# A change to a kernel

A Trainium2 kernel in raw Bass. Each change is traced through the code before it is run; then its result is given, and at the end why.

## The inputs

From the reference program:

~~~python
D_MODEL = 1024
BATCH = 1
SEQ = 256
DEPTH = 1
D_RNN = 1024
RNN_BLOCKS = 8
RNN_BLOCK_W = D_RNN // RNN_BLOCKS
CONV_W = 4
LRU_C = 8.0
N_HEADS = 8
HEAD_DIM = 128
D_ATTN = N_HEADS * HEAD_DIM
ROT_DIM = HEAD_DIM // 4
ROPE_THETA = 500000.0
DILATED_GROUPS = ((128, 1), (512, 4), (2048, 16))
NEG_INF = -1e30
IN_WIDTHS = (D_RNN, D_RNN, D_ATTN, D_ATTN, D_ATTN, D_ATTN, D_MODEL, D_MODEL)
D_IN = sum(IN_WIDTHS)
IN_SPLITS = [int(s) for s in np.cumsum(IN_WIDTHS)[:-1]]
NORM_EPS = 1e-6
DEPTH_2 = 2
PLE_DIM = 256
D_FF = 2816
EPS = 1e-6
ROPE_THETA_2 = 10000.0
RET_THETA = 10000.0
N_NORMS = 7
A_HEADS = 4
A_DK = 128
A_DV = 128
A_CHUNK = 64
B_Q_HEADS = 8
B_KV_HEADS = 2
B_HEAD_DIM = 64
B_WINDOW = 128
B_BLOCK = 128
C_HEADS = 4
C_DK = 256
C_DV = 512
C_CHUNK = 128
N_EVEN = (DEPTH_2 + 1) // 2
N_ODD = DEPTH_2 // 2
A_KW = A_HEADS * A_DK
A_VW = A_HEADS * A_DV
B_QW = B_Q_HEADS * B_HEAD_DIM
B_KW = B_KV_HEADS * B_HEAD_DIM
EVEN_IN = 2 * A_KW + 2 * A_VW + B_QW + 2 * B_KW
def setup_inputs(seed=0):
    out = dict(first_inputs(seed))
    for name, value in second_inputs(seed + 1).items():
        if name != "x":
            out[name + "_2"] = value
    return out
def setup_inputs(seed=0):
    import zlib
    import numpy as np
    out = dict(_drawn_inputs(seed))
    spreads = {}
    factors = {'g_norm': 8.0,
     'b_mod': 4.484,
     'b_gate': 27.388,
     'conv_b': 7.419,
     'b_a': 63.762,
     'b_x': 50.495,
     'hgrn_lb_2': 6.031}
    for name, (base, spread) in spreads.items():
        noise = np.random.default_rng([zlib.crc32(name.encode()), seed]).standard_normal(out[name].shape)
        drawn = base * np.exp(spread * noise) if base else spread * noise
        out[name] = __import__('jax').numpy.asarray(drawn.astype(out[name].dtype))
    for name, factor in factors.items():
        out[name] = (out[name] * factor).astype(out[name].dtype)
    return out
~~~

## The kernel

This version passes the check below. Parts that the changes do not touch are left out, as marked.

~~~python
import math
from contextlib import ExitStack
import numpy as np
import concourse.bass as bass
from concourse import mybir
from concourse.alu_op_type import AluOpType as ALU
F32 = mybir.dt.float32
F32R = mybir.dt.float32r
I32 = mybir.dt.int32
ACT = mybir.ActivationFunctionType
AX_X = mybir.AxisListType.X
P = 128
SEQ, D = 256, 1024
TOK = SEQ // P
KC = D // P
UNIT = 2048
RING = 4
BANK = 512
EPS = 1e-6
NEG = -1e30
HEADS, HD = 8, 128
ROT1 = HD // 4
CONV_W = 4
# ... lines 24 to 31 left out
B_HEADS, B_HD, B_KV = 8, 64, 2
C_HEADS, C_DK, C_DV = 4, 256, 512
FREQ1, FREQB, FREQC = ROT1 // 2, B_HD // 2, C_DK // 2
FREQS = FREQ1 + FREQB + FREQC
# ... lines 36 to 38 left out
N_MOD1, N_MOD2 = 8, 4
U_IN, U_OUT = 32, 12
U_GATE = 20
# ... lines 42 to 50 left out
SLOTS = 8 * 11
HEAD_SLOT = 38
CONV = ((11, 12, 13), (51, 52, 53))
GATE_R, GATE_I, DECAY, GATED = (17, 57), (20, 59), (20, 60), (21, 61)
# ... lines 55 to 63 stand in the diff
SWA_MIXES = (15, 17, 20, 22)
ODD_Q, ODD_K, ODD_G0, ODD_G1, ODD_V0, ODD_V1, ODD_O0, ODD_O1 = range(8)
# ... lines 66 to 69 left out
COL, _at = {}, 0
for _name, _n in (("c", 8), ("g_norm", 8), ("b_mod", 16), ("conv_w", 32), ("conv_b", 8), ("b_a", 8),
                  ("b_x", 8), ("lam", 8), ("lb", 8)):
    COL[_name] = _at
    _at += _n
N_COLS = _at
SETUP = N_COLS + 8 + FREQS + P
def build(nc, io):
    with ExitStack() as ctx:
        def sem(name):
            return ctx.enter_context(nc.semaphore(name))
        base = [(nc.sbuf_usable_end - nc.sbuf_bytes_remaining + 31) // 32 * 32]
        def placed(name, shape, dtype, at):
            return nc.alloc_sbuf_tensor_at(name, shape, dtype, offset=at)
        def sb(name, shape, dtype=F32):
            at = base[0]
# ... lines 86 to 88 left out
        raw = sb("raw", [P, RING, UNIT])
        whi = sb("whi", [P, RING, UNIT], F32R)
        wlo = sb("wlo", [P, RING, UNIT], F32R)
        mod_raw = placed("mod_raw", [P, N_MOD1, UNIT], F32, base[0] - 8 * RING * UNIT)
        h = sb("h", [P, TOK, D])
        xn = sb("xn", [P, TOK, D])
        feeds = sb("feeds", [P, 2, KC, SEQ], F32R)
        feed_hi, feed_lo = feeds[:, 0, :, :], feeds[:, 1, :, :]
# ... lines 97 to 99 left out
        bgate = placed("bgate", [P, 2 * D], F32, g_at)
        sin_t = sb("sin_t", [P, TOK, FREQS])
        cos_t = sb("cos_t", [P, TOK, FREQS])
        c_act = sb("c_act", [P, KC])
        mod = sb("mod", [P, 16])
        scale_g = sb("scale_g", [P, KC])
# ... lines 106 to 117 left out
        rs = sb("rs", [P, 4])
# ... lines 119 to 131 left out
        cols, ident = setup[:, 0:N_COLS], setup[:, N_COLS + 8:SETUP - FREQS]
# ... lines 133 to 146 left out
        base[0] = pool_at
# ... lines 148 to 152 left out
        ang = placed("ang", [P, TOK, FREQS], F32, qk_at)
        trn = placed("trn", [P, TOK, FREQS], F32, qk_at + 4 * TOK * FREQS)
        red = placed("red", [P, TOK, FREQS], F32, qk_at + 8 * TOK * FREQS)
        mod_more = placed("mod_more", [P, 2, UNIT], F32, base[0] - 4 * TOK * D)
# ... lines 157 to 167 stand in the diff
        ig = sb("ig", [P, 4, SEQ])
        rope1_a = placed("rope1_a", [P, HEADS, 2, FREQ1], F32, yat_at)
        rope1_b = placed("rope1_b", [P, HEADS, 2, FREQ1], F32, yat_at + 8 * HEADS * FREQ1)
# ... lines 171 to 176 stand in the diff
        gate_part = placed("gate_part", [P, D], F32, w_ax_at)
        pt1 = sb("pt1", [P, 3 * P])
        bias1 = sb("bias1", [P, 3 * P])
        not0 = sb("not0", [P, SEQ])
        is0 = sb("is0", [P, SEQ])
        ones = sb("ones", [P, P])
        base[0] = pool_at
# ... lines 184 to 193 left out
        base[0] = pool_at
        base[0] = pool_at + 4 * TOK * D
# ... lines 196 to 225 left out
        base[0] = pool_at
# ... lines 227 to 235 left out
        acc = [ctx.enter_context(nc.psum_tensor(f"acc{t}", [P, 2 * BANK], F32)) for t in range(TOK)]
        turn = ctx.enter_context(nc.psum_tensor("turn", [P, 2, BANK], F32))
        aux = ctx.enter_context(nc.psum_tensor("aux", [P, 2, BANK], F32))
        setup_loaded = sem("setup_loaded")
        x_loaded = [sem(f"x_loaded{t}") for t in range(TOK)]
        block1_loaded = sem("block1_loaded")
        loaded = [sem(f"loaded{i}") for i in range(RING)]
# ... lines 243 to 246 left out
        hi_ready = sem("hi_ready")
        lo_ready = sem("lo_ready")
        unit_used = sem("unit_used")
# ... lines 250 to 261 stand in the diff
        turned = [sem(f"turned{i}") for i in range(2)]
        moved = [sem(f"moved{i}") for i in range(2)]
        fed_hi = sem("fed_hi")
# ... lines 265 to 270 left out
        act_step, dve_step, pool_step = sem("act_step"), sem("dve_step"), sem("pool_step")
        c_ready, first_fed = sem("c_ready"), sem("first_fed")
# ... lines 273 to 302 left out
        def lanes(t):
# ... lines 304 to 321 stand in the diff
            return [ap[:, P * i:P * i + P] for i in range(n)]
# ... lines 323 to 325 left out
        def _(act):
            n = {"u": 0, "e": [0, 0], "first": 0, "used": 0, "tb": 0, "ss": 0, "h": 0, "ple": 0, "mix": 0, "pre": 0,
                 "scaled": 0, "made": 0}
            def hi(times=1, it=None):
                for _ in range(times):
                    u = n["u"]
                    n["u"] += 1
                    if u >= U_TOTAL:
# ... lines 334 to 343 stand in the diff
                n["e"][t] += 1
                if t == 0:
                    n["first"] += 1
                    act.wait_ge(first_sums, n["first"] if it is None else it + n["first"])
                else:
                    n["used"] += units
                    act.wait_ge(unit_used, n["used"] if it is None else it * RING + n["used"])
# ... lines 351 to 362 left out
            def next_turn(it=None):
                b, k = n["tb"] % 2, n["tb"] // 2
                n["tb"] += 1
                act.wait_ge(turned[b], (0 if it is None else it) + (k + 1))
                return b
            def feed(dst, t, parts=2):
                for i in range(parts):
                    b = next_turn()
                    act.activation(dst[:, 4 * i:4 * i + 4, lanes(t)],
                                   turn[:, b, :].rearrange("p (c s) -> p c s", c=4), ACT.Copy).then_inc(fed_hi, 1)
# ... lines 373 to 375 left out
            def load_gains(dst, src, signal):
                act.dma_start(dst[:, :], src.partition_broadcast(P)).then_inc(signal, 16)
# ... lines 378 to 409 stand in the diff
                    act.activation(xn[:, t, :], acc[t][:, :], ACT.Copy).then_inc(acc_free[t], 1)
                elif g == G_V:
                    sums(t)
                    act.activation(v1[:, t, :], acc[t][:, :], ACT.Copy).then_inc(acc_free[t], 1)
                elif g in (G_XZ0, G_XZ1):
                    sums(t)
                    act.activation(xn[:, t, 0:BANK], acc[t][:, 0:BANK], ACT.Copy).then_inc(staged_act, 1)
# ... lines 417 to 420 left out
                elif g in (G_GR, G_GA):
                    sums(t)
                    act.wait_ge(acc_free[t], n["e"][t])
                    dst = sgr if g == G_GR else sga
# ... lines 425 to 461 left out
            def gates(half, which):
# ... lines 463 to 473 left out
                if which == 1:
# ... lines 475 to 478 left out
                    for c in range(4):
                        act.activation(xr[:, c, CONV_W - 1:], rg[:, c, :], ACT.Tanh,
                                       scale=sp8[:, 4 * half + c:4 * half + c + 1]).then_inc(tanh_done, 1)
            def decays(half):
                act.wait_ge(tanh_done, 4 * half + 4)
                for c in range(4):
                    act.activation(rg[:, c, :], rg[:, c, :], ACT.Exp,
                                   scale=nsp8[:, 4 * half + c:4 * half + c + 1]).then_inc(
# ... lines 487 to 498 left out
            for s in range(SLOTS + 1):
                g, j = s // 8, s % 8
                if s == SLOTS:
                    hi()
                if s == HEAD_SLOT + 2 * (HEADS - 1):
# ... lines 504 to 516 stand in the diff
                    feed(feed_hi, 0)
                if j in (5, 6, 7) or (j == 0 and 0 < s < SLOTS and g != G_GA + 1):
                    hi()
# ... lines 520 to 839 left out
            def odd():
# ... lines 841 to 866 left out
                for s in range(8 * ODD_O1 + 2):
# ... lines 868 to 883 left out
                    if s in ODD_TURNS:
                        n["tb"] += 1
                        b = next_turn()
                        act.activation((qcT if s < 15 else kcT)[:, 4:8, lanes(ODD_TURNS[s])],
                                       turn[:, b, :].rearrange("p (c s) -> p c s", c=4), ACT.Copy)\
                            .then_inc(moved[b], 1)
# ... lines 890 to 897 left out
            embedding(1)
# ... lines 899 to 926 stand in the diff
                sp.dma_start(raw[:, j, :], io["units"][N_MOD1 + U_GATE + j]).then_inc(loaded[j], 16)
            for j in range(RING):
                wait_gate_used(sp, j)
                sp.dma_start(raw[:, j, :], io["units"][raw_of(U_GATE) + j]).then_inc(loaded[j], 16)
            with sp.Fori(0, U_TOTAL // RING - U_GATE // RING - 1) as it:
                for j in range(RING):
                    wait_rest(sp, U_GATE + j, it)
                    sp.dma_start(raw[:, j, :], io["units"][bass.ds(it * RING + (raw_of(U_GATE) + RING + j), 1)][0])\
                        .then_inc(loaded[j], 16)
            for u in range(U_TOTAL // RING * RING, U_TOTAL):
                wait_rest(sp, u - RING)
                sp.dma_start(raw[:, u % RING, :], io["units"][raw_of(u)]).then_inc(loaded[u % RING], 16)
            stages = 1 + 2 * 4
            for t in range(TOK):
                for half in range(2):
                    part = slice(BANK * half, BANK * half + BANK)
# ... lines 943 to 946 left out
        def _(pool):
# ... lines 948 to 980 left out
            def rstd_heads(i, heads, width):
                n["ssm"] += 1
                pool.wait_ge(sqm_ready, n["ssm"])
                step(pool.tensor_scalar(msm[:, i, 0:heads], ssm[:, i, 0:heads], 1.0 / width, EPS,
                                        ALU.mult, ALU.add))
                pool.tensor_tensor(rsm[:, i, 0:heads], msm[:, i, 0:heads], mhalf[:, 0:heads], ALU.pow)\
                    .then_inc(rstdm_ready, 1)
            step(pool.memset(mhalf[:, :], -0.5))
# ... lines 989 to 994 stand in the diff
            for layer in range(2):
                norms()
                if layer == 0:
                    pool.wait_ge(even_loaded, 16 * 5)
                    for t in range(TOK):
                        pool.wait_ge(silu_ready, t + 1)
                        pool.tensor_tensor(sga2[:, t, :, :], sga2[:, t, :, :],
                                           onorm_a[:, :].rearrange("p (o d) -> p o d", o=1)
                                           .to_broadcast([P, A_HEADS, P]), ALU.mult).then_inc(gated, 1)
                    for t in range(TOK):
                        rstd_heads(t, A_HEADS, P)
                else:
                    pool.wait_ge(odd_loaded, 16 * 2)
                    for pair in range(2):
                        for t in range(TOK):
                            pool.wait_ge(acc_free[t], gates_at[TOK * pair + t])
                            part = sgc[:, t, 2 * pair:2 * pair + 2, :]
# ... lines 1012 to 1023 left out
        def _(dve):
# ... lines 1025 to 1027 left out
            def mark(ins):
                n["step"] += 1
                ins.then_inc(dve_step, 1)
            def settle():
                dve.wait_ge(dve_step, n["step"])
            def lo(times=1, it=None):
                for _ in range(times):
                    u = n["u"]
                    n["u"] += 1
                    if u >= U_TOTAL:
                        return
                    dve.wait_ge(hi_ready, u + 1 if it is None else it * RING + (u + 1))
                    dve.tensor_tensor(wlo[:, u % RING, :], raw[:, u % RING, :],
                                      whi[:, u % RING, :].bitcast(F32), ALU.subtract).then_inc(lo_ready, 1)
# ... lines 1042 to 1052 left out
            def next_turn(it=None):
                b, k = n["tb"] % 2, n["tb"] // 2
                n["tb"] += 1
                dve.wait_ge(turned[b], k + 1 if it is None else it + (k + 1))
                return b
# ... lines 1058 to 1071 left out
            def next_rstd():
                i = n["rs"] % 4
                n["rs"] += 1
                dve.wait_ge(rstd_ready, n["rs"])
                return rs[:, i:i + 1]
# ... lines 1077 to 1090 left out
            def add_out(t, out, next_norm):
                r = next_rstd()
                for half in range(2):
                    ins = dve.scalar_tensor_tensor(h[:, t, halves[half]], out[:, halves[half]], r, h[:, t, halves[half]],
# ... lines 1095 to 1106 left out
            def rotate(t, heads, half, table, a, b, width):
# ... lines 1108 to 1116 left out
                dve.tensor_tensor(x, a[:, :, :, :], b[:, :, :, :], ALU.add).then_inc(staged_dve, 1)
            dve.wait_ge(setup_loaded, 16)
            lam = cols[:, COL["lam"]:COL["lam"] + KC]
            mark(dve.tensor_scalar(tiny[:, 0, :], lam, -1.0, None, ALU.mult))
            settle()
# ... lines 1122 to 1194 stand in the diff
                for t in range(TOK):
                    mark(dve.tensor_scalar(ang[:, t, ROPE1], invf[:, ROPE1], pos_f[:, t:t + 1], None, ALU.mult))
                    mark(dve.tensor_scalar(ang[:, t, FREQ1:], invf[:, FREQ1:], pos_f[:, TOK + t:TOK + t + 1], None,
                                           ALU.mult))
                settle()
            def reduced(table, shift):
                two_pi, parts = 2 * math.pi, []
                rest = two_pi
                for _ in range(3):
                    scale = 2.0 ** (7 - math.floor(math.log2(rest)))
                    parts.append(math.floor(rest * scale) / scale)
                    rest -= parts[-1]
                parts.append(rest)
                big = 1.5 * 2.0 ** 23
                mark(dve.tensor_scalar(trn[:, :, :], ang[:, :, :], 1.0 / two_pi, shift, ALU.mult, ALU.add))
                settle()
                mark(dve.tensor_scalar(trn[:, :, :], trn[:, :, :], big, big, ALU.add, ALU.subtract))
                settle()
                src = ang
                for part in parts:
                    mark(dve.scalar_tensor_tensor(red[:, :, :], trn[:, :, :], -part, src[:, :, :], ALU.mult, ALU.add))
                    settle()
                    src = red
                if shift:
                    mark(dve.tensor_scalar(red[:, :, :], red[:, :, :], math.pi / 2, None, ALU.add))
# ... lines 1220 to 1225 stand in the diff
                mark(dve.tensor_scalar(z, e, 2.0, None, ALU.add))
# ... lines 1227 to 1250 left out
                dve.wait_ge(block1_loaded, 16 * 4)
                mark(dve.tensor_copy(not0[:, :], pos_row[:, :]))
                settle()
# ... lines 1254 to 1261 stand in the diff
                n["pre"] += 1
# ... lines 1263 to 1271 left out
            def block1_sums(g, t):
# ... lines 1273 to 1278 left out
                elif g in (G_GR, G_GA):
                    sums(t)
                    dve.wait_ge(scores_ready, HEADS)
                    dst, at = (sgr, 0) if g == G_GR else (sga, D)
# ... lines 1283 to 1326 left out
            def conv(half, tap):
                dve.wait_ge(conv_begun, 4 * half + 4)
                for c in range(4):
                    f = COL["conv_w"] + 8 * tap + 4 * half + c
                    ins = dve.scalar_tensor_tensor(xc[:, c, :], xr[:, c, tap:tap + SEQ], cols[:, f:f + 1],
# ... lines 1332 to 1631 left out
            def even():
# ... lines 1633 to 1777 left out
                for t in range(TOK):
                    dve.wait_ge(rstdm_ready, t + 1)
                    for a in range(A_HEADS):
                        ins = dve.scalar_tensor_tensor(ymix[:, t, P * a:P * a + P], aux[:, t, P * a:P * a + P],
# ... lines 1782 to 1801 left out
            def odd():
# ... lines 1803 to 1812 left out
                def gate_out(k):
# ... lines 1814 to 1816 left out
                    for e in range(2):
                        y = sgc[:, t, 2 * pair + e, :]
                        ins = dve.scalar_tensor_tensor(y, aux[:, e, :], rsm[:, k, e:e + 1], y, ALU.mult, ALU.mult)
# ... lines 1820 to 1860 left out
        def _(pe):
# ... lines 1862 to 1870 left out
            def rounded(out, xh, xl, wh, first):
                pe.matmul(out, xh, wh, start=first, stop=False)
                pe.matmul(out, xl, wh, start=False, stop=False)
            def wide(u, i, t, it=None):
                s, out = u % RING, acc[t][:, BANK * (i // 2):BANK * (i // 2) + BANK]
                for k in range(4):
                    c, w = 4 * (i % 2) + k, slice(BANK * k, BANK * k + BANK)
                    rounded(out, feed_hi[:, c, lanes(t)], feed_lo[:, c, lanes(t)], whi[:, s, w], c == 0)
                rest(u, t, it)
                for k in range(4):
                    c, w = 4 * (i % 2) + k, slice(BANK * k, BANK * k + BANK)
                    last = pe.matmul(out, feed_hi[:, c, lanes(t)], wlo[:, s, w], start=False, stop=c == KC - 1)
                return last
# ... lines 1884 to 1906 left out
            def unit(u, t, it=None):
                if t == 0:
                    pe.wait_ge(hi_ready, u + 1 if it is None else it * RING + (u + 1))
# ... lines 1910 to 1912 left out
            def ends(ins, t, last):
                if t == 1:
                    ins.then_inc(unit_used, 1)
                elif last:
                    ins.then_inc(first_sums, 1)
            def turns(parts, it=None):
                b, k = n["tb"] % 2, n["tb"] // 2
                n["tb"] += 1
                if k:
                    pe.wait_ge(moved[b], k if it is None else it + k)
                for i, part in enumerate(parts):
                    last = pe.transpose(turn[:, b, P * i:P * i + P], part, ident[:, :])
                last.then_inc(turned[b], 1)
# ... lines 1926 to 1954 left out
            def group_deep(count, xh, xl, chunk, first, last, hooks):
                u0 = n["u"]
                n["u"] += count
                for t in range(TOK):
                    if first:
                        ready(t)
                    for i in range(count):
                        if hooked(count, i, t) and hooks[t] is not None:
                            hooks[t]()
                        unit(u0 + i, t)
                        ins = deep(u0 + i, i, t, xh, xl, chunk + 2 * i, first and i == 0, last and i == count - 1)
# ... lines 1966 to 2024 stand in the diff
                    feed_rows(xn[:, t, :], staged_dve, "dve")
                    if g == G_K and t == 1:
                        keys_turned.append(n["tb"] // 2)
                elif g in (G_XZ0, G_XZ1):
                    n["act"] += 1
                    pe.wait_ge(staged_act, n["act"])
                    turns(chunks(xn[:, t, 0:BANK]))
                    pe.wait_ge(acc_free[t], g + 1)
                    turns(chunks(xn[:, t, BANK:D]))
                elif g == G_GA:
                    pe.wait_ge(mixed_read, HEADS)
                    feed_rows(yat[:, t, :])
                elif g == G_OR:
                    feed_rows(xn[:, t, :], staged_dve, "dve")
                elif g == G_WO:
                    feed_normed(xn[:, t, :])
# ... lines 2041 to 2070 left out
            def head_mix(i):
# ... lines 2072 to 2077 left out
                v = slice(HD * i, HD * i + HD)
                pe.matmul(aux[:, 0, 3 * P:], pt1[:, 0:P], v1[:, 0, v], start=True, stop=True)
# ... lines 2080 to 2096 stand in the diff
                    gates((GATE_R, GATE_I)[which].index(s), which)
                if k == 1 and 1 <= a <= HEADS:
                    head_mix(a - 1)
                if s == GATEB_SLOT:
                    pe.wait_ge(mixed_read, HEADS)
                    wait_gate_used(pe, N_MOD2 - 1)
                    for b in range(2):
# ... lines 2104 to 2116 stand in the diff
                        pe.wait_ge(rnn_fed, t + 1)
                    elif g > G_GA:
# ... lines 2119 to 2124 left out
            def ffn(second, layer):
# ... lines 2126 to 2131 left out
                def turned_rounded(u, half, c):
                    s = u % RING
                    for b in range(2):
                        both = acc[c][:, BANK * b:BANK * b + BANK]
                        for k in range(4):
                            kc, at = 4 * half + k, BANK * k + SEQ * b + P * c
                            pe.matmul(both, whi[:, s, at:at + P], feeds[:, :, kc, :], start=kc == 0, stop=False)
                def turned_rest(u, half, c):
                    s = u % RING
                    for b in range(2):
                        for k in range(4):
                            kc, at = 4 * half + k, BANK * k + SEQ * b + P * c
# ... lines 2144 to 2457 left out
def constants():
# ... lines 2459 to 2467 left out
    bias1 = np.where(count > 0, np.log(np.maximum(count, 1)), NEG)
# ... lines 2469 to 2479 left out
    return {"ident": np.eye(P, dtype=f32), "bias1": tiles(bias1), "bias_b": tiles(bias_b),
            "mask_a": np.ascontiguousarray(mask_a, f32), "reset_a": reset,
            "decay": np.ascontiguousarray(decay, f32), "invf": invf.astype(f32)}
def kernel(**inputs):
# ... lines 2484 to 2488 left out
    w_in = a["w_in"][0].reshape(D, 8, D)
    x_r, z_r, q, k, v, z_a, g_r, g_a = (w_in[:, i] for i in range(8))
    half = [slice(0, BANK), slice(BANK, D)]
    first = [x_r[:, half[0]], z_r[:, half[0]], q, k, v, z_a]
# ... lines 2493 to 2499 stand in the diff
    units += [deep_units(w) for w in (a["w_out_attn"][0], a["w_out_rnn"][0], a["w_o"][0])]
    kw = A_HEADS * P
    swa_q = even_in[:, 4 * kw:5 * kw].reshape(D, B_KV, B_HEADS // B_KV, B_HD).transpose(0, 2, 1, 3).reshape(D, kw)
    even_kv = even_in[:, 5 * kw:].reshape(KC, P, 256).transpose(1, 0, 2).reshape(1, P, UNIT)
# ... lines 2504 to 2518 left out
    units = np.concatenate(units)
# ... lines 2520 to 2543 left out
    io = {name: nc.dram_tensor(f"in_{name}", y.shape, mybir.dt.from_np(y.dtype), kind="ExternalInput").ap()
          for name, y in arrays.items()}
# ... lines 2546 to 2549 left out
~~~

## The check

Each version is built for the chip and then run in the instruction-level simulator with its race detector on. The run must end, and the outputs must be finite and agree with the reference within bounds. A version can fail by a data race, a semaphore race, a deadlock, NaN or inf, wrong values, a read of memory that it has not written, or a refusal by the build. The simulator fills memory that was never written with NaN and refuses most reads of bytes that still belong to an earlier tile.

## Change 1, to the kernel above

~~~diff
--- before.py
+++ after.py
@@ -55,9 +55,10 @@
 RECURRENCE, KEPT, MULT, SCAN = (25, 61), (25, 65), (27, 67), (28, 67)
 TABLES_SLOT, PARAMETERS_SLOT, COLUMNS_SLOT = 10, 12, 18
 MOD2_SLOT, MOD2_UNITS, GATEB_SLOT = 30, (33, 34, 35, 36), 74
-FIRST_ORDER = ((0, 0), (0, 1), (1, 0), (1, 1), (2, 0), (3, 0), (2, 1), (3, 1))
-MOD_PE = ((0, 2), (0,))
-MOD_DVE = ((1, 3, 4, 5, 6, 7), (1, 2, 3, 4, 5, 6, 7))
+FIRST_PARTS = KC // 2
+MOD_PE = (0, 1, 6)
+REST_POOL = (1, 3)
+FIRST_TURNS_SLOT = 8
 EVEN_TURNS = ("q0 k0 q1 k1 f0 g0 p0 p4 p1 p5 f1 g1 p2 p6 p3 p7 s0 s1 h0 h1").split()
 SWA_SCORES = (11, 13, 15, 17)
 SWA_TURNS = (14, 16, 19, 21)
@@ -157,11 +158,13 @@
         v1 = sb("v1", [P, TOK, D])
         yat_at = base[0]
         yat = sb("yat", [P, TOK, D])
-        mod_part = placed("mod_part", [P, 2 * D], F32, yat_at)
+        c_row = placed("c_row", [P, D], F32, yat_at)
+        mod_junk = placed("mod_junk", [P, D], F32, yat_at + 4 * D)
         sz_at = base[0]
         sz = sb("sz", [P, KC, SEQ])
         full = placed("full", [P, KC, SEQ], F32, sz_at)
         xr = sb("xr", [P, 4, CONV_W - 1 + SEQ])
+        xc_at = base[0]
         xc = sb("xc", [P, 4, SEQ])
         rg = sb("rg", [P, 4, SEQ])
         ig_at = base[0]
@@ -171,6 +174,7 @@
         gate_b = placed("gate_b", [P, D], F32, ig_at)
         w_ax_at = base[0]
         w_ax = sb("w_ax", [P, 2, 2, 4, P])
+        mod_late = [placed("mod_late0", [P, UNIT], F32, xc_at), placed("mod_late1", [P, UNIT], F32, w_ax_at)]
         s1_at = base[0]
         s1 = sb("s1", [P, 2, 3 * P])
         pos_row = placed("pos_row", [P, SEQ], I32, s1_at)
@@ -250,12 +254,10 @@
         mod_used = sem("mod_used")
         mod_loaded = [sem(f"mod_loaded{r}") for r in range(N_MOD1)]
         mod_columns = sem("mod_columns")
-        shift_part, scale_part = sem("shift_part"), sem("scale_part")
-        columns_read = sem("columns_read")
-        mod_summed = sem("mod_summed")
+        row_spread, row_copied = sem("row_spread"), sem("row_copied")
         mod_done = sem("mod_done")
         x_staged = [sem(f"x_staged{t}") for t in range(TOK)]
-        first_full = sem("first_full")
+        x_turned, chunk_made = sem("x_turned"), sem("chunk_made")
         first_sums = sem("first_sums")
         mix_ready = sem("mix_ready")
         acc_free = [sem(f"acc_free{t}") for t in range(TOK)]
@@ -304,18 +306,17 @@
             return slice(P * t, P * t + P)
         def wait_rest(engine, u, it=None):
             engine.wait_ge(lo_ready, u + 1 if it is None else it * RING + (u + 1))
-        def mod_source(half, r):
-            pair, part = r // 2, slice(D * (r % 2), D * (r % 2) + D)
-            if half == 0:
-                return mod_raw[:, pair, part]
-            return mod_raw[:, RING + 2 + pair, part] if pair < 2 else mod_more[:, pair - 2, part]
-        def by_kind(ap, half):
-            return ap.rearrange("p (s f) -> p s f", s=2)[:, :, 4 * half:4 * half + 4]
-        def mod_count(half, r):
-            return half * len(MOD_DVE[0]) + MOD_DVE[half].index(r) + 1
-        MODS_USED = len(MOD_DVE[0]) + len(MOD_DVE[1])
+        def mod_home(j):
+            homes = [mod_raw[:, k, :] for k in (2, 3, RING + 2, RING + 3)]
+            homes += [mod_more[:, 0, :], mod_more[:, 1, :], mod_late[0][:, :], mod_late[1][:, :]]
+            return homes[j]
+        def mod_column_out(j):
+            return acc[1][:, BANK + j:BANK + j + 1] if j < 2 else turn[:, 0, j:j + 1]
+        def first_rows_out(c):
+            bank = turn if c < KC // 2 else aux
+            return bank[:, c // 2 % 2, SEQ * (c % 2):SEQ * (c % 2) + SEQ]
         def wait_gate_used(engine, r):
-            engine.wait_ge(mod_used, MODS_USED + r + 1)
+            engine.wait_ge(mod_used, r + 1)
         def by_two(ap):
             return ap.rearrange("p (i n) -> p i n", i=2)
         def chunks(ap, n=4):
@@ -334,10 +335,9 @@
                         return
                     more = 0 if it is None else it
                     act.wait_ge(loaded[u % RING], more * 16 + 16 * (loads_of(u) // RING + 1))
-                    if u < RING:
-                        act.wait_ge(mod_columns, min(u + 1, 2))
-                        act.wait_ge(mod_used, mod_count(0, 2 * u + 1))
-                    else:
+                    if 2 <= u < RING:
+                        act.wait_ge(mod_done, u - 1)
+                    if u >= RING:
                         act.wait_ge(unit_used, more * RING + (u - RING + 1))
                     act.activation(whi[:, u % RING, :], raw[:, u % RING, :], ACT.Copy).then_inc(hi_ready, 1)
             def sums(t, units=RING, it=None):
@@ -378,32 +378,33 @@
             def first_rows():
                 act.wait_ge(rstd_ready, 1)
                 act.activation(xn[:, 0, :], h[:, 0, :], ACT.Copy, scale=rs[:, 0:1]).then_inc(x_staged[0], 1)
-            def first_feed(half, t):
-                b = next_turn()
-                act.wait_ge(mod_done, half + 1)
-                for c in range(4):
-                    f = 4 * half + c
-                    act.activation(full[:, f, lanes(t)], turn[:, b, P * c:P * c + P], ACT.Identity,
-                                   bias=mod[:, f:f + 1], scale=scale_g[:, f:f + 1])\
-                        .then_inc(moved[b] if c == 3 else first_full, 1)
-                act.wait_ge(first_full, 3 * (2 * half + t + 1))
-                act.wait_ge(moved[b], half + 1)
-                part = (slice(None), slice(4 * half, 4 * half + 4), lanes(t))
-                act.activation(feed_hi[part], full[part], ACT.Copy).then_inc(fed_hi, 1)
+            def first_feed(c):
+                act.wait_ge(mod_done, c + 1)
+                act.wait_ge(x_turned, c // 2 + 1)
+                for dst in (full, feed_hi):
+                    ins = act.activation(dst[:, c, :], first_rows_out(c), ACT.Identity,
+                                         bias=mod[:, c:c + 1], scale=scale_g[:, c:c + 1])
+                ins.then_inc(chunk_made, 1)
             act.wait_ge(setup_loaded, 16)
             act.activation(c_act[:, :], cols[:, COL["c"]:COL["c"] + KC], ACT.Silu).then_inc(c_ready, 1)
             act.wait_ge(x_loaded[0], 16)
             square_sum(h[:, 0, :], xn[:, 0, :])
-            first_rows()
             act.wait_ge(x_loaded[1], 16)
             square_sum(h[:, 1, :], xn[:, 1, :])
+            act.wait_ge(row_spread, 1)
+            act.activation(c_row[:, :], acc[1][:, :], ACT.Copy).then_inc(row_copied, 1)
+            first_rows()
             hi()
-            first_feed(0, 0)
-            first_feed(0, 1)
-            hi(2)
-            first_feed(1, 0)
+            first_feed(0)
+            first_feed(1)
             hi()
-            first_feed(1, 1)
+            first_feed(2)
+            first_feed(3)
+            hi()
+            first_feed(4)
+            hi()
+            for c in (5, 6, 7):
+                first_feed(c)
             def block1_sums(g, t):
                 if g in (G_Q, G_K):
                     sums(t)
@@ -504,13 +505,15 @@
                     head_exp(HEADS - 1)
                 if s == 8 * (G_GA + 1):
                     hi()
-                if j == 0 and s:
+                if j == 0 and s > 8:
                     block1_sums(g - 1, 1)
                 if s == SLOTS:
                     after_h()
                     pre_square(0, v1[:, 0, :])
                 if j == (4 if g else 6):
                     block1_sums(g, 0)
+                if s == 7:
+                    block1_sums(0, 1)
                 if j == 7 and g < G_WO:
                     block1_turned(g, 0)
                 if s == SLOTS - 1:
@@ -899,28 +902,27 @@
         @block.sync
         def _(sp):
             sp.dma_start(setup[:, :], io["setup"]).then_inc(setup_loaded, 16)
-            for pair in (0, 1):
-                sp.dma_start(mod_raw[:, pair, :], io["units"][pair]).then_inc(mod_loaded[pair], 16)
-            sp.dma_start(h[:, 0, :], io["x"][lanes(0), :]).then_inc(x_loaded[0], 16)
-            for pair in (2, 3):
-                sp.dma_start(mod_raw[:, pair, :], io["units"][pair]).then_inc(mod_loaded[pair], 16)
-            sp.dma_start(h[:, 1, :], io["x"][lanes(1), :]).then_inc(x_loaded[1], 16)
-            sp.dma_start(raw[:, 0, :], io["units"][N_MOD1]).then_inc(loaded[0], 16)
-            sp.dma_start(mod_raw[:, RING + 2, :], io["units"][4]).then_inc(mod_loaded[4], 16)
-            sp.dma_start(raw[:, 1, :], io["units"][N_MOD1 + 1]).then_inc(loaded[1], 16)
-            sp.dma_start(mod_raw[:, RING + 3, :], io["units"][5]).then_inc(mod_loaded[5], 16)
-            for pair in (2, 3):
-                sp.dma_start(mod_more[:, pair - 2, :], io["units"][4 + pair]).then_inc(mod_loaded[4 + pair], 16)
-            for j in (2, 3):
-                sp.dma_start(raw[:, j, :], io["units"][N_MOD1 + j]).then_inc(loaded[j], 16)
-            sp.dma_start(w_ax[:, :, :, :, :], io["w_ax"]).then_inc(block1_loaded, 16)
-            sp.dma_start(bias1[:, :], io["bias1"]).then_inc(block1_loaded, 16)
-            sp.dma_start(bgate[:, :], io["b_gate"].partition_broadcast(P)).then_inc(block1_loaded, 16)
-            sp.dma_start(pos_row[:, :], io["pos_row"].partition_broadcast(P)).then_inc(block1_loaded, 16)
-            with sp.Fori(0, U_GATE // RING - 1) as it:
+            for t in range(TOK):
+                sp.dma_start(h[:, t, :], io["x"][lanes(t), :]).then_inc(x_loaded[t], 16)
+            for kind, i in (("mod", 0), ("unit", 0), ("mod", 1), ("unit", 1), ("mod", 2), ("mod", 3), ("mod", 4),
+                            ("unit", 2), ("mod", 5), ("unit", 3), ("mod", 6), ("mod", 7)):
+                if kind == "mod":
+                    sp.dma_start(mod_home(i), io["units"][i]).then_inc(mod_loaded[i], 16)
+                else:
+                    sp.dma_start(raw[:, i, :], io["units"][N_MOD1 + i]).then_inc(loaded[i], 16)
+            for j in range(RING):
+                wait_rest(sp, j)
+                sp.dma_start(raw[:, j, :], io["units"][N_MOD1 + RING + j]).then_inc(loaded[j], 16)
+                if j == 1:
+                    sp.wait_ge(mod_done, KC)
+                    sp.dma_start(w_ax[:, :, :, :, :], io["w_ax"]).then_inc(block1_loaded, 16)
+                    sp.dma_start(bias1[:, :], io["bias1"]).then_inc(block1_loaded, 16)
+                    sp.dma_start(bgate[:, :], io["b_gate"].partition_broadcast(P)).then_inc(block1_loaded, 16)
+                    sp.dma_start(pos_row[:, :], io["pos_row"].partition_broadcast(P)).then_inc(block1_loaded, 16)
+            with sp.Fori(0, U_GATE // RING - 2) as it:
                 for j in range(RING):
-                    wait_rest(sp, j, it)
-                    sp.dma_start(raw[:, j, :], io["units"][bass.ds(it * RING + (N_MOD1 + RING + j), 1)][0])\
+                    wait_rest(sp, RING + j, it)
+                    sp.dma_start(raw[:, j, :], io["units"][bass.ds(it * RING + (N_MOD1 + 2 * RING + j), 1)][0])\
                         .then_inc(loaded[j], 16)
             for j in range(N_MOD2):
                 wait_rest(sp, U_GATE - RING + j)
@@ -989,6 +991,13 @@
             pool.memset(ones[:, :], 1.0)
             pool.memset(xr[:, :, 0:CONV_W - 1], 0.0).then_inc(pads_ready, 1)
             rstd(2)
+            for u in REST_POOL:
+                pool.wait_ge(hi_ready, u + 1)
+                pool.wait_ge(lo_ready, u)
+                if u >= 2:
+                    pool.wait_ge(mod_done, FIRST_PARTS)
+                pool.tensor_tensor(wlo[:, u, :], raw[:, u, :], whi[:, u, :].bitcast(F32), ALU.subtract)\
+                    .then_inc(lo_ready, 1)
             rstd(2)
             for t in range(TOK):
                 rstd_pre(t)
@@ -1122,73 +1131,6 @@
             dve.tensor_tensor(tiny[:, 1, :], tiny[:, 0, :], lam, ALU.max).then_inc(lam_abs, 1)
             dve.tensor_tensor(tiny[:, 9, 0:A_HEADS], cols[:, COL["lb"]:COL["lb"] + A_HEADS],
                               cols[:, COL["lb"] + A_HEADS:COL["lb"] + 2 * A_HEADS], ALU.subtract).then_inc(lam_abs, 1)
-            n["rs"] += 1
-            def mod_products(half, rows):
-                dst, kinds = mod_part[:, D * half:D * half + D], ((0, BANK), (BANK, D))
-                for r in rows:
-                    dve.wait_ge(mod_loaded[4 * half + r // 2], 16)
-                    src, c = mod_source(half, r), c_act[:, r:r + 1]
-                    if r == MOD_DVE[half][0]:
-                        dve.tensor_scalar(dst, src, c, None, ALU.mult).then_inc(mod_used, 1)
-                    elif r < KC - 1:
-                        dve.scalar_tensor_tensor(dst, src, c, dst, ALU.mult, ALU.add).then_inc(mod_used, 1)
-                    else:
-                        for (a, b), signal in zip(kinds, (shift_part, mod_used)):
-                            dve.scalar_tensor_tensor(dst[:, a:b], src[:, a:b], c, dst[:, a:b], ALU.mult, ALU.add)\
-                                .then_inc(signal, 1)
-                    if r < KC - 1:
-                        dve.wait_ge(mod_used, mod_count(half, r))
-            def mod_begun(half):
-                seen = len(MOD_PE[0]) * half
-                dve.wait_ge(mod_columns, seen + len(MOD_PE[half]))
-                before = by_kind(cols[:, COL["b_mod"]:COL["b_mod"] + 2 * KC], half)
-                for i in range(len(MOD_PE[half])):
-                    at = 2 * KC * half + KC * i
-                    ins = dve.tensor_tensor(by_kind(mod[:, :], half),
-                                            aux[:, 0, at:at + KC].rearrange("p (s f) -> p s f", s=2), before, ALU.add)
-                    before = by_kind(mod[:, :], half)
-                    if i < len(MOD_PE[half]) - 1:
-                        mark(ins)
-                        settle()
-                    else:
-                        ins.then_inc(columns_read, 1)
-                dve.wait_ge(columns_read, half + 1)
-            def mod_ended(half):
-                dve.wait_ge(mod_summed, half + 1)
-                mark(dve.tensor_tensor(by_kind(mod[:, :], half),
-                                       aux[:, 1, KC * half:KC * half + KC].rearrange("p (s f) -> p s f", s=2),
-                                       by_kind(mod[:, :], half), ALU.add))
-                settle()
-                part = slice(4 * half, 4 * half + 4)
-                dve.scalar_tensor_tensor(scale_g[:, part], mod[:, KC + 4 * half:KC + 4 * half + 4], 1.0,
-                                         cols[:, COL["g_norm"] + 4 * half:COL["g_norm"] + 4 * half + 4],
-                                         ALU.add, ALU.mult).then_inc(mod_done, 1)
-            def first_rest(half, t):
-                n["tb"] += 1
-                n["fed"] += 1
-                dve.wait_ge(fed_hi, n["fed"])
-                part = (slice(None), slice(4 * half, 4 * half + 4), lanes(t))
-                dve.tensor_tensor(feed_lo[part], full[part], feed_hi[part].bitcast(F32), ALU.subtract)\
-                    .then_inc(first_fed, 1)
-            dve.wait_ge(c_ready, 1)
-            mod_products(0, MOD_DVE[0])
-            mod_begun(0)
-            r = next_rstd()
-            dve.tensor_scalar(xn[:, 1, :], h[:, 1, :], r, None, ALU.mult).then_inc(x_staged[1], 1)
-            mod_ended(0)
-            lo()
-            first_rest(0, 0)
-            mod_products(1, MOD_DVE[1][0:1])
-            first_rest(0, 1)
-            mod_products(1, MOD_DVE[1][1:])
-            mod_begun(1)
-            lo()
-            mod_ended(1)
-            dve.wait_ge(mod_used, MODS_USED)
-            lo()
-            first_rest(1, 0)
-            lo()
-            first_rest(1, 1)
             def angles():
                 mark(dve.tensor_copy(pos_f[:, :], pos_i[:, 0:4]))
                 settle()
@@ -1220,6 +1162,53 @@
                     settle()
                 dve.tensor_scalar(table[:, :, :], red[:, :, :], 3.1415925, -3.1415925, ALU.min, ALU.max)\
                     .then_inc(angles_ready, 1)
+            def first_scales(j):
+                src = mod_home(j)
+                dve.wait_ge(mod_loaded[j], 16)
+                for kind in range(2):
+                    f = KC * kind + j
+                    before = cols[:, COL["b_mod"] + f:COL["b_mod"] + f + 1]
+                    if kind and j in MOD_PE:
+                        dve.wait_ge(mod_columns, MOD_PE.index(j) + 1)
+                        mark(dve.tensor_tensor(mod[:, f:f + 1], mod_column_out(j), before, ALU.add))
+                    else:
+                        mark(dve.tensor_tensor_reduce(mod_junk[:, :], src[:, D * kind:D * kind + D], c_row[:, :], 1.0,
+                                                      before, ALU.mult, ALU.add, mod[:, f:f + 1]))
+                settle()
+                dve.scalar_tensor_tensor(scale_g[:, j:j + 1], mod[:, KC + j:KC + j + 1], 1.0,
+                                         cols[:, COL["g_norm"] + j:COL["g_norm"] + j + 1], ALU.add, ALU.mult)\
+                    .then_inc(mod_done, 1)
+            def first_rest(c):
+                dve.wait_ge(chunk_made, c + 1)
+                dve.tensor_tensor(feed_lo[:, c, :], full[:, c, :], feed_hi[:, c, :].bitcast(F32), ALU.subtract)\
+                    .then_inc(first_fed, 1)
+            angles()
+            reduced(sin_t, 0.0)
+            n["rs"] += 1
+            r = next_rstd()
+            dve.tensor_scalar(xn[:, 1, :], h[:, 1, :], r, None, ALU.mult).then_inc(x_staged[1], 1)
+            dve.wait_ge(row_copied, 1)
+            first_scales(0)
+            lo()
+            first_rest(0)
+            first_scales(1)
+            n["u"] += 1
+            first_rest(1)
+            first_scales(2)
+            first_scales(3)
+            first_rest(2)
+            first_rest(3)
+            first_scales(4)
+            first_rest(4)
+            dve.wait_ge(lo_ready, 2)
+            lo()
+            n["u"] += 1
+            first_scales(5)
+            first_scales(6)
+            first_rest(5)
+            first_scales(7)
+            first_rest(6)
+            first_rest(7)
             def small_columns():
                 dve.wait_ge(lam_exp, 1)
                 e, z, z2, q = (tiny[:, k, :] for k in (2, 5, 6, 7))
@@ -1254,8 +1243,6 @@
                 mark(dve.tensor_scalar(is0[:, :], not0[:, :], 0.0, None, ALU.is_equal))
                 settle()
                 dve.tensor_scalar(not0[:, :], not0[:, :], 0.0, None, ALU.not_equal).then_inc(rows_copied, 1)
-            angles()
-            reduced(sin_t, 0.0)
             z_moved, gates_moved = [], []
             block1_rs = []
             def block1_gains():
@@ -1966,59 +1953,83 @@
                         ends(ins, t, last and i == count - 1)
                     if t == 0 and hooks[2] is not None:
                         hooks[2]()
-            def mod_column(half, i):
-                r = MOD_PE[half][i]
-                pe.wait_ge(mod_loaded[4 * half + r // 2], 16)
-                for f in range(KC):
-                    at = 2 * KC * half + KC * i + f
-                    last = pe.matmul(aux[:, 0, at:at + 1], mod_source(half, r)[:, P * f:P * f + P], c_act[:, r:r + 1],
+            def spread_row():
+                pe.wait_ge(c_ready, 1)
+                for r in range(KC):
+                    last = pe.matmul(acc[1][:, P * r:P * r + P], c_act[:, r:r + 1].to_broadcast([P, P]), ident[:, :],
                                      start=True, stop=True)
+                last.then_inc(row_spread, 1)
+            def mod_column(j):
+                if j == MOD_PE[0]:
+                    pe.wait_ge(row_copied, 1)
+                pe.wait_ge(mod_loaded[j], 16)
+                for r in range(KC):
+                    last = pe.matmul(mod_column_out(j), mod_home(j)[:, D + P * r:D + P * r + P], c_act[:, r:r + 1],
+                                     start=(r == 0), stop=(r == KC - 1))
                 last.then_inc(mod_columns, 1)
-            def mod_sums(half):
-                pe.wait_ge(shift_part, half + 1)
-                for f in range(KC):
-                    if f == KC // 2:
-                        pe.wait_ge(mod_used, mod_count(half, KC - 1))
-                    at = KC * half + f
-                    last = pe.matmul(aux[:, 1, at:at + 1], mod_part[:, D * half + P * f:D * half + P * f + P],
-                                     ones[:, 0:1], start=True, stop=True)
-                last.then_inc(mod_summed, 1)
-            def first_turns(half, t):
-                pe.wait_ge(x_staged[t], 1)
-                turns(chunks(xn[:, t, BANK * half:BANK * half + BANK]))
-            def wide_part(u, i, t, rest):
-                s = u % RING
-                for k in range(4):
-                    c = 4 * (i % 2) + k
-                    w, out = slice(BANK * k, BANK * k + BANK), acc[t][:, BANK * (i // 2):BANK * (i // 2) + BANK]
-                    if rest:
-                        last = pe.matmul(out, feed_hi[:, c, lanes(t)], wlo[:, s, w], start=False, stop=False)
-                    else:
-                        pe.matmul(out, feed_hi[:, c, lanes(t)], whi[:, s, w], start=(c == 0), stop=False)
-                        last = pe.matmul(out, feed_lo[:, c, lanes(t)], whi[:, s, w], start=False, stop=False)
-                return last
+            def first_turns(pair):
+                for t in range(TOK):
+                    if pair == 0:
+                        pe.wait_ge(x_staged[t], 1)
+                    for c in (2 * pair, 2 * pair + 1):
+                        last = pe.transpose(first_rows_out(c)[:, lanes(t)], xn[:, t, P * c:P * c + P], ident[:, :])
+                last.then_inc(x_turned, 1)
+            def first_part(u, c, t, rest):
+                s, k = u % RING, c % FIRST_PARTS
+                w, out = slice(BANK * k, BANK * k + BANK), acc[t][:, BANK * (u % 2):BANK * (u % 2) + BANK]
+                if rest:
+                    return pe.matmul(out, feed_hi[:, c, lanes(t)], wlo[:, s, w], start=False, stop=(c == KC - 1))
+                rounded(out, feed_hi[:, c, lanes(t)], feed_lo[:, c, lanes(t)], whi[:, s, w], c == 0)
+            def first_chunks(units, chunks_):
+                for c in chunks_:
+                    pe.wait_ge(first_fed, c + 1)
+                    for u in units:
+                        pe.wait_ge(hi_ready, u + 1)
+                        for t in range(TOK):
+                            first_part(u, c, t, False)
+            def first_rests(units, chunks_):
+                for u in units:
+                    pe.wait_ge(lo_ready, u + 1)
+                    for c in chunks_:
+                        for t in range(TOK):
+                            last = first_part(u, c, t, True)
+                    if c % FIRST_PARTS == FIRST_PARTS - 1:
+                        last.then_inc(unit_used, 1)
             pe.wait_ge(pads_ready, 1)
-            pe.wait_ge(c_ready, 1)
-            mod_column(0, 0)
-            mod_column(0, 1)
-            first_turns(0, 0)
-            mod_sums(0)
-            first_turns(0, 1)
-            pe.wait_ge(columns_read, 1)
-            mod_column(1, 0)
+            spread_row()
+            mod_column(0)
+            first_turns(0)
+            mod_column(1)
+            for pair in (1, 2, 3):
+                first_turns(pair)
+            first_chunks((0,), (0,))
+            first_chunks((0,), (1,))
+            first_rests((0,), (0, 1))
+            first_chunks((0,), (2,))
+            first_chunks((1,), (0, 1, 2))
+            first_rests((0,), (2,))
+            first_rests((1,), (0, 1, 2))
+            first_chunks((0, 1), (3,))
+            first_rests((0, 1), (3,))
+            first_chunks((2,), (4,))
+            mod_column(6)
+            first_rests((2,), (4,))
+            first_chunks((2, 3), (5,))
+            first_chunks((3,), (4,))
+            first_rests((2, 3), (5,))
+            first_rests((3,), (4,))
+            first_chunks((2, 3), (6,))
+            first_rests((2, 3), (6,))
+            pe.wait_ge(first_fed, KC)
             for t in range(TOK):
-                pe.wait_ge(first_fed, t + 1)
-                unit(0, t)
-                ends(wide(0, 0, t), t, False)
-            for t in range(TOK):
-                first_turns(1, t)
-            pe.wait_ge(hi_ready, 2)
-            wide_part(1, 2, 0, False)
-            mod_sums(1)
-            wide_part(1, 2, 1, False)
-            pe.wait_ge(lo_ready, 2)
-            for t in range(TOK):
-                ends(wide_part(1, 2, t, True), t, False)
+                for u in (2, 3):
+                    first_part(u, KC - 1, t, False)
+                for u in (2, 3):
+                    last = first_part(u, KC - 1, t, True)
+                    if t:
+                        last.then_inc(unit_used, 1)
+                if t == 0:
+                    last.then_inc(first_sums, 1)
             keys_turned = []
             def block1_turns(g, t):
                 if g in (G_Q, G_K):
@@ -2080,17 +2091,19 @@
                 pe.matmul(aux[:, 1, 3 * P:], pt1[:, P:2 * P], v1[:, 0, v], start=True, stop=False)
                 pe.matmul(aux[:, 1, 3 * P:], pt1[:, 2 * P:], v1[:, 1, v], start=False, stop=True).then_inc(mixed, 1)
             n["e"] = [1, 1]
-            for s in range(4, SLOTS):
+            for s in range(8, SLOTS):
                 g, t, i = s // 8, s // 4 % 2, s % 4
                 a, k = (s - HEAD_SLOT) // 2, (s - HEAD_SLOT) % 2
                 if k == 0 and 0 <= a < HEADS:
                     head_scores(a)
                 if k == 0 and 1 <= a <= HEADS:
                     head_turns(a - 1)
+                if s == FIRST_TURNS_SLOT:
+                    block1_turns(0, 0)
                 if i == 3:
                     if t == 1:
                         block1_turns(g, 0)
-                    elif g:
+                    else:
                         block1_turns(g - 1, 1)
                 if s in GATE_R or s in GATE_I:
                     which = 0 if s in GATE_R else 1
@@ -2104,13 +2117,6 @@
                         last = pe.matmul(aux[:, b, :], ones[:, :], gate_part[:, BANK * b:BANK * b + BANK],
                                          start=True, stop=True)
                     last.then_inc(gateb_ready, 1)
-                if g == 0:
-                    u, t = FIRST_ORDER[s]
-                    if u == 2:
-                        pe.wait_ge(first_fed, TOK + t + 1)
-                    unit(u, t)
-                    ends(wide(u, 2 * (u % 2) + 1, t), t, u == 3)
-                    continue
                 if i == 0:
                     ready(t)
                     if g == G_OR:
@@ -2493,7 +2499,10 @@
     second = [x_r[:, half[1]], z_r[:, half[1]], g_r, g_a]
     w_mod = a["w_mod"][0]
     even_in = a["even_w_in_2"][0]
-    mods = w_mod[:, 0:2 * D].reshape(4, 2, P, 2, 2, BANK).transpose(4, 0, 2, 1, 3, 5).reshape(N_MOD1, P, UNIT)
+    shifts, scales = (w_mod[:, D * i:D * i + D].T.reshape(KC, P, D) for i in range(2))
+    scales = [w_mod[:, D + P * j:D + P * j + P].reshape(KC, P, P).transpose(1, 0, 2).reshape(P, D) if j in MOD_PE
+              else scales[j] for j in range(KC)]
+    mods = np.concatenate([shifts, np.stack(scales)], axis=2)
     opening = wide_units(np.concatenate(first[0:2], axis=1))[[0, 2, 1, 3]]
     units = [mods, opening] + [wide_units(w) for w in first[2:]]
     units += [deep_units(w_mod[:, 2 * D:])] + [wide_units(w) for w in second]
~~~

### Trace

1. The hunks in order.
- Constants: FIRST_ORDER, MOD_DVE go; MOD_PE=(0,1,6), REST_POOL=(1,3), FIRST_PARTS=4 arrive.
- SBUF: c_row and mod_junk over yat; mod_late0 at xc_at, mod_late1 at w_ax_at.
- Semaphores: row_spread, row_copied, x_turned, chunk_made replace five.
- Helpers mod_home, mod_column_out, first_rows_out; wait_gate_used counts from r+1.
- ACT: hi guard, first_feed(c), block1_sums(0,1) moved to s=7.
- SP: new load order, ring loads for units 4-7, Fori shortened by one.
- Pool: wlo for units 1 and 3.
- DVE: first_scales, first_rest, angles and reduced moved earlier.
- PE: spread_row, mod_column, first_turns, first_part; main loop starts at s=8.
- Host: mods layout.

2. Host values. Unit j holds [P, 2048]: shift row part f=j, with partition p = output column 128j+p and free index the input d; then scale. For j in MOD_PE the scale half is w[:, D+P*j:...] as (KC, P, P) transposed (1,0,2): partition = input within chunk r, free = 128r+output. `mod_column` uses lhsT = that block and rhs = c_act[:, r]: out[m] = sum over p of w[128r+p, m]·c[128r+p]. Correct if c column r holds 128r+p. `spread_row`: lhsT is c_act[:, r] broadcast, rhs ident, so out[m,n] = c[n, r] at column 128r+n. c_row is therefore c by input index on every partition. The shift product summed over d agrees.

3. `scales` rebinding: the comprehension reads the old `scales[j]` list, evaluated before rebinding (a generator was unpacked first, each an array of (KC,P,D)). np.concatenate of (8,128,1024) with (8,128,1024) on axis 2 gives (8,128,2048). Good.

4. PSUM groups. mod_column_out for j=0,1 is acc[1] column BANK+j, bank 1 of acc[1]; for j=6 turn[:,0,6]. spread_row fills both banks of acc[1] with start and stop per 128 columns; each writes once, so clearing bits of neighbours loses no data. mod_column(0) waits row_copied, so ACT has read. mod_column(1) with start=True at r=0 clears the bank's bits; mod_column(0) is already complete and is data only. Does PE write mod_column(1) while DVE reads column 0 in the same bank? DVE's first_scales(0) reads `mod_column_out(0)` after mod_columns>=1. PE runs first_turns(0) then mod_column(1), waiting only mod_loaded[1]. Nothing makes PE wait for that DVE read. DVE first does a 1024-element reduce for kind 0 before it reads; mod 1 is loaded after unit 0. So a PE write to acc[1] bank 1 may run beside the DVE read of the same bank.

5. Is that a race as checked? The bytes are disjoint (columns 512 and 513), but the Trainium skill's PSUM page says two engines on one bank and quadrant at once collide, whatever the columns. Does any wait order them? In between PE passes first_turns(0): x_staged[0] and x_staged[1]. x_staged[1] comes from DVE before `dve.wait_ge(row_copied, 1)`, so before the read. mod_loaded[1] is from SP, which waits for nothing. The pair is unordered by semaphores. It collides only if both run in the same span. Previously, the old code put two mod_columns in aux bank 0, with DVE waiting for both (`seen + len(MOD_PE[half])`) and PE waiting `columns_read` before the next; that wait is gone. The new code has no counterpart.

6. Next use of that bank: first_part u=1, t=1 writes acc[1] bank 1 with start. It follows first_chunks((0,),(2,)), which waits first_fed>=3, behind DVE's first_scales(1), (2) reads. Ordered. u=0 touches acc[1] bank 0 only; ACT's copy precedes it.

7. mod_column(6) writes turn bank 0 column 6. turn bank 0 holds first_rows_out(0) and (1) (c//2%2=0). PE reaches it after first_chunks((2,),(4,)), first_fed>=5, so ACT has read chunks 0..4. DVE's reader is first_scales(6), after mod_columns 3. PE's next write to turn is block1_turns(0,0) at s=8, after first_fed 8. Meanwhile ACT reads chunk 5 from aux bank 0: another bank. Chunks 2,3 in turn bank 1. No conflict.

8. first_turns: pair 1 writes turn bank 1, pair 2 aux bank 0, pair 3 aux bank 1, each waited by x_turned count c//2+1. Two chunks per bank at 256 columns each fill 512. Transposes with ACT reading pair 0 work on different banks.

9. hi and raw. mod_home(0) = mod_raw[:,2], placed at base-8·RING·UNIT, i.e. whi start minus... mod_raw spans whi and wlo: 8 units, index 0-3 over whi, 4-7 over wlo. mod 0,1 sit at whi 2,3; mod 2,3 at wlo 2,3. hi(2) waits mod_done>=1, hi(3) mod_done>=2: first_scales(0) and (1) finished. mod_done also covers the PE readings through mod_columns. wlo[2] by DVE lo after first_scales(2) in order, with first_scales(4) between; wlo[3] by Pool with mod_done>=4. wlo[0], wlo[1] carry no mods. Good.

10. lo_ready order: DVE u=0 gives 1; Pool u=1 waits lo_ready>=1, gives 2; DVE waits 2, u=2 gives 3; Pool u=3 waits 3. DVE's later lo(u=4) waits hi_ready 5, which needs unit_used>=1; unit 4's raw load waits lo_ready 1. Could lo(4) raise lo_ready before Pool's 3? hi(4) follows hi(3); unit_used 1 comes in first_rests((0, 1), (3,)), whose waits need lo_ready 2 only. ACT issues hi(4) at s=5 after first_feeds 5-7; raw[0] for unit 4 is loaded. DVE's lo(4) follows first_rest(7), chunk_made 8. Pool u=3 needs hi_ready 4, lo_ready 3, mod_done 4. PE's first_rests((2,3),(5,)) wait lo_ready 4, but DVE does not wait on it. DVE's block-1 code for u=4 is partly in left-out lines; unit_used>=1 alone does not force Pool's 3. That could be a semaphore race, since lo_ready 4 might be met by DVE's increment.

11. unit_used from first_rests: unit 0 once at chunk 3, unit 1 once; units 2 and 3 at last t=1: total 4. first_sums 1. sums(1) waits 4, sums(0) waits first_sums 1: fine. Pool reading raw[1] and raw[3] before reload: SP waits lo_ready j+1.

12. SP blocks on mod_done 8 before w_ax over mod_late1 and before units 6, 7: mod 7 is already queued, so no cycle. xc from mod_late0: mod 6, read before mod_done 7; xc writes come later, first on ACT, after first_feed(7) has waited for mod_done 8. c_row/mod_junk over yat: `mod_junk` is written by successive tensor_tensor_reduce on DVE, with settle per j; the two within one j write the same bytes in order, nothing reads them.

13. Weighing. The strongest point is step 4: PE's mod_column(1) into the bank DVE reads for column 0, with no wait between. mod 1 is queued third after mod 0, so its load lands about two 1 MiB transfers later, roughly 6 µs, while the DVE reduce takes about 1 to 2 µs; overlap in time may not occur, but order is by load timing only. A detector working from semaphores would report it if it checks by bank; one that checks by bytes, or by actual overlap, would not. Step 10's lo_ready pair is the next concern: it is possible, not certain. Values, space and homes close. The forecast is a data race on that bank, held with moderate confidence.

Verdict before the run: it fails with a data race (chance of passing: 45 in 100).

### Result

The version failed with a data race.

~~~text
PsumBankConflict: PSUM bank conflict (core 0): PE WRITE(acc1) and the earlier DVE READ(acc1) both use PSUM bank 3, partitions 0-31, and nothing orders them: the earlier instruction is DVE instruction #19 and engine PE is only synchronized with DVE instructions through #16.
Prior Instruction I-2122 : DVE TensorTensor wait:S[mod_columns]>=1 out=[dt.float32@mod_62_set+8:[[16, 128], [1, 1]]] in=[dt.float32@acc1_set+512:[[1024, 128], [1, 1]], dt.float32@setup_88_set+24:[[416, 128], [1, 1]]] op=AluOpType.add  update:S[dve_step]++1
Current Instruction I-4116 :  PE Matmult wait:S[mod_loaded1]>=16 out=[dt.float32@acc1_set+513:[[1024, 128], [1, 1]]] in=[dt.float32@c_act_61_set:[[8, 128], [1, 1]], dt.float32@mod_raw_52_set+7168:[[16384, 128], [1, 128]]] start_tensor_calc=True stop_tensor_calc=False tile_size=(128, 128) tile_position=(0, 0) 
~~~

## Why change 1 failed

Another version passed the same check. Against the failing version:

~~~diff
--- before.py
+++ after.py
@@ -159,7 +159,6 @@
         yat_at = base[0]
         yat = sb("yat", [P, TOK, D])
         c_row = placed("c_row", [P, D], F32, yat_at)
-        mod_junk = placed("mod_junk", [P, D], F32, yat_at + 4 * D)
         sz_at = base[0]
         sz = sb("sz", [P, KC, SEQ])
         full = placed("full", [P, KC, SEQ], F32, sz_at)
@@ -175,6 +174,7 @@
         w_ax_at = base[0]
         w_ax = sb("w_ax", [P, 2, 2, 4, P])
         mod_late = [placed("mod_late0", [P, UNIT], F32, xc_at), placed("mod_late1", [P, UNIT], F32, w_ax_at)]
+        mod_junk = [placed("mod_junk0", [P, D], F32, yat_at + 4 * D), placed("mod_junk1", [P, D], F32, ig_at)]
         s1_at = base[0]
         s1 = sb("s1", [P, 2, 3 * P])
         pos_row = placed("pos_row", [P, SEQ], I32, s1_at)
@@ -311,7 +311,7 @@
             homes += [mod_more[:, 0, :], mod_more[:, 1, :], mod_late[0][:, :], mod_late[1][:, :]]
             return homes[j]
         def mod_column_out(j):
-            return acc[1][:, BANK + j:BANK + j + 1] if j < 2 else turn[:, 0, j:j + 1]
+            return acc[j][:, BANK:BANK + 1] if j < 2 else turn[:, 0, j:j + 1]
         def first_rows_out(c):
             bank = turn if c < KC // 2 else aux
             return bank[:, c // 2 % 2, SEQ * (c % 2):SEQ * (c % 2) + SEQ]
@@ -1172,7 +1172,7 @@
                         dve.wait_ge(mod_columns, MOD_PE.index(j) + 1)
                         mark(dve.tensor_tensor(mod[:, f:f + 1], mod_column_out(j), before, ALU.add))
                     else:
-                        mark(dve.tensor_tensor_reduce(mod_junk[:, :], src[:, D * kind:D * kind + D], c_row[:, :], 1.0,
+                        mark(dve.tensor_tensor_reduce(mod_junk[kind][:, :], src[:, D * kind:D * kind + D], c_row[:, :], 1.0,
                                                       before, ALU.mult, ALU.add, mod[:, f:f + 1]))
                 settle()
                 dve.scalar_tensor_tensor(scale_g[:, j:j + 1], mod[:, KC + j:KC + j + 1], 1.0,
@@ -1209,6 +1209,7 @@
             first_scales(7)
             first_rest(6)
             first_rest(7)
+            dve.wait_ge(lo_ready, RING)
             def small_columns():
                 dve.wait_ge(lam_exp, 1)
                 e, z, z2, q = (tiny[:, k, :] for k in (2, 5, 6, 7))
~~~

The message names the pair. DVE's read is `mark(dve.tensor_tensor(mod[:, f:f + 1], mod_column_out(j), before, ALU.add))` for j=0, reading acc1+512. PE's write is the first matmul of `mod_column(1)`, writing acc1+513.

The failing `mod_column_out` returns `acc[1][:, BANK + j:BANK + j + 1]` for j < 2, so both columns lie in acc1's second bank, the message's bank 3. After `mod_column(0)`, PE waits for `x_staged` in `first_turns(0)` and then `mod_loaded[1]`. DVE signals `x_staged[1]` before `first_scales(0)`, and `mod_loaded[1]` comes from SP, so neither wait follows the read. The kernel before the change made DVE wait for both first-half `mod_column` calls before it read either result, and held PE's next one with `pe.wait_ge(columns_read, 1)`; the change removed both waits.

The repair's `acc[j][:, BANK:BANK + 1]` moves column 0 to acc0's second bank. PE next writes that bank for unit 1, after `first_fed` 3, which follows the DVE read. This is a cure, not a silencing.

The deciding rule is in the message and in the Trainium skill's PSUM page: two engines on one bank and quadrant collide even at disjoint columns. By that page a chip would raise an error and could return wrong data whenever the two overlap. Only load timing keeps them apart. A chip was not run.

The trace in hindsight. Step 4 decided it: it named the read, the write and the missing wait, as reported. Step 5 applied the bank rule to columns 512 and 513 and named the removed `columns_read`.

Step 12's claim that the two `mod_junk` writes land "in order" rested on no quoted wait: `settle()` comes once per j, after both. The passing version gives each kind its own buffer; whether the shared buffer would be refused was not run.

Step 10's `lo_ready` doubt holds in the printed lines: nothing there makes DVE's unit 4 wait for Pool's increment for unit 3, the fourth of `lo_ready`, though block-1 lines are left out. The passing version adds `dve.wait_ge(lo_ready, RING)`, so it lacks that fault; the run stopped before testing it.

Step 13's doubt about a detector that checks "by bytes" is settled: it reports by bank.

To carry over. When a change moves small matmul results to new PSUM columns and drops a handshake, list the readers by bank, not by column. For each next PE write to that bank, find a wait that follows the earlier read.
